# A change to a kernel

A Trainium2 kernel in Tile. Each change is traced through the code before it is run; then its result is given, and at the end why.

## The inputs

From the reference program:

~~~python
D_MODEL = 1024
BATCH = 1
SEQ = 1024
DEPTH = 2
HEAD_DIM = 64
N_HEADS_TOTAL = D_MODEL // HEAD_DIM
N_MEM_HEADS = 4
N_MIX_HEADS = N_HEADS_TOTAL - N_MEM_HEADS
D_MIX = N_MIX_HEADS * HEAD_DIM
D_MEMQ = N_MEM_HEADS * HEAD_DIM
MEM_TOKENS = 256
D_FF = 2816
CONV_WIDTH = 3
ROPE_THETA = 10000.0
Q_BLOCK = 128
DILATED_BRANCHES = ((128, 1), (512, 4), (2048, 16))
N_MIXERS = 2
N_A_LAYERS = (DEPTH + 1) // 2
N_B_LAYERS = DEPTH // 2
FOX_IN = 3 * D_MIX + N_MIX_HEADS + D_MEMQ
DIL_IN = 3 * D_MIX + D_MEMQ
NORM_EPS = 1e-6
NEG = -1e30
kernel_name = 'hybrid_fox_dilated_memory_convffn'
_drawn_inputs = setup_inputs
def setup_inputs(seed: int = 0) -> dict:
    key = jax.random.key(seed)
    ks = jax.random.split(key, 16)
    f32 = jnp.float32
    nrm = lambda k, shape, scale: jax.random.normal(k, shape, f32) * scale
    forget_bias_init = 3.0
    return {
        'x': nrm(ks[0], (BATCH, SEQ, D_MODEL), 1.0),
        'mem': nrm(ks[1], (BATCH, MEM_TOKENS, D_MODEL), 1.0),
        'norm_mix': 1.0 + nrm(ks[2], (DEPTH, D_MODEL), 0.1),
        'norm_mem': 1.0 + nrm(ks[3], (DEPTH, D_MODEL), 0.1),
        'norm_ffn': 1.0 + nrm(ks[4], (DEPTH, D_MODEL), 0.1),
        'w_in_fox': nrm(ks[5], (N_A_LAYERS, D_MODEL, FOX_IN), D_MODEL ** -0.5),
        'b_forget': forget_bias_init + nrm(ks[6], (N_A_LAYERS, N_MIX_HEADS), 0.5),
        'w_in_dil': nrm(ks[7], (N_B_LAYERS, D_MODEL, DIL_IN), D_MODEL ** -0.5),
        'w_mem_kv': nrm(ks[8], (DEPTH, D_MODEL, 2 * D_MEMQ), D_MODEL ** -0.5),
        'w_out': nrm(ks[9], (DEPTH, D_MODEL, D_MODEL), D_MODEL ** -0.5),
        'w_up': nrm(ks[10], (DEPTH, D_MODEL, 2 * D_FF), D_MODEL ** -0.5),
        'conv_w': nrm(ks[11], (DEPTH, CONV_WIDTH, 2 * D_FF), CONV_WIDTH ** -0.5),
        'conv_b': nrm(ks[12], (DEPTH, 2 * D_FF), 0.02),
        'w_down': nrm(ks[13], (DEPTH, D_FF, D_MODEL), D_FF ** -0.5),
        'norm_final': 1.0 + nrm(ks[14], (D_MODEL,), 0.1),
    }
def setup_inputs(seed=0):
    import zlib
    import numpy as np
    out = dict(_drawn_inputs(seed))
    spreads = {}
    factors = {'norm_mem': 4.923, 'conv_b': 2.773}
    for name, (base, spread) in spreads.items():
        noise = np.random.default_rng([zlib.crc32(name.encode()), seed]).standard_normal(out[name].shape)
        drawn = base * np.exp(spread * noise) if base else spread * noise
        out[name] = __import__('jax').numpy.asarray(drawn.astype(out[name].dtype))
    for name, factor in factors.items():
        out[name] = (out[name] * factor).astype(out[name].dtype)
    return out
~~~

## The kernel

This version passes the check below. Parts that the changes do not touch are left out, as marked.

~~~python
import itertools
import concourse.bass as bass
from concourse import mybir
from concourse._compat import with_exitstack
F32 = mybir.dt.float32
R32 = mybir.dt.float32r
BF16 = mybir.dt.bfloat16
AF = mybir.ActivationFunctionType
ALU = mybir.AluOpType
AX = mybir.AxisListType
P = 128
T = 1024
KD = 8
NT = T // P
HT = 512
MT = 256
NMIX = 12
NPAIR = NMIX // 2
FFC = 22
GROUPS = [4, 4, 4, 4, 2, 4]
EPS = 1e-6
WC = 512
BIG = 3.0e38
@with_exitstack
def trunk(ctx, tc, a, out):
    nc = tc.nc
    sb = ctx.enter_context(tc.tile_pool(name="sb", bufs=1))
    pp = ctx.enter_context(tc.tile_pool(name="ps", bufs=1, space=bass.MemoryType.PSUM))
    dram = ctx.enter_context(tc.tile_pool(name="dram", bufs=1, space=bass.MemoryType.DRAM))
    def big(name, dt=R32):
        return sb.tile([P, 8, 2 * P], dt, tag="v", name=name, bufs=3)
    def qk(name, dt=R32):
        return sb.tile([P, T], dt, tag="qk", name=name, bufs=10)
    def ptt(name, shape, dt=R32):
        return sb.tile(shape, dt, tag="pt", name=name, bufs=6)
    def yt(name):
        return sb.tile([P, T], F32, tag="P", name=name, bufs=3)
    def tab(name):
        return sb.tile([P, T], F32, tag="tab", name=name, bufs=3)
    def sqt(name, dt=F32):
        return sb.tile([P, HT], dt, tag="sq", name=name, bufs=5)
    def small(name, w=4, tag="m", bufs=8):
        return sb.tile([P, w], F32, tag=tag, name=name, bufs=bufs)
    PS = pp.tile([P, 8, HT], F32, name="PS")
    BANKS = {"s": (0, 1, 2), "tp": (3, 4), "p": (5, 6), "o": (7,)}
    rot = {}
    busy = set()
    def bank_of(key, ids):
        while True:
            rot[key] = rot.get(key, -1) + 1
            b = ids[rot[key] % len(ids)]
            if b not in busy:
                rot["last"] = b
                return PS[:, b, :]
    def bank(tag):
        return bank_of(tag, BANKS[tag])
    def psp():
        return bank("p")
    ident = sb.tile([P, P], F32, name="ident")
    ones = sb.tile([P, P], F32, name="ones")
    identb = sb.tile([P, P], BF16, name="identb")
    trim = sb.tile([P, P], BF16, name="trim")
    gains = sb.tile([P, 7, KD], F32, name="gains")
    mhalf = sb.tile([P, 4], F32, name="mhalf")
    nc.vector.memset(ones, 1.0)
    nc.vector.memset(mhalf, -0.5)
    warm = small("warm")
    nc.scalar.activation(warm, mhalf, AF.Square)
    nc.scalar.dma_start(gains, a["gains"])
    nc.scalar.dma_start(ident, a["c_ident"])
    nc.scalar.dma_start(identb, a["c_identb"])
    nc.scalar.dma_start(trim, a["c_trim"])
    o_scr = [[dram.tile([P, T], F32, name=f"oscr{l}_{c}") for c in range(KD)] for l in range(2)]
    h_scr = [[dram.tile([P, HT], F32, name=f"hscr{c}_{h}") for h in range(2)] for c in range(KD)]
    hf_scr = [[[dram.tile([P, HT], F32, name=f"hfscr{l}_{c}_{h}") for h in range(2)] for c in range(KD)]
              for l in range(2)]
    g_scr = [[dram.tile([P, T], F32, name=f"gscr{l}_{j}") for j in range(FFC)] for l in range(2)]
    c_scr = dram.tile([NMIX, T], F32, name="cscr")
    def move(dst, src):
        nc.sync.dma_start(dst.bitcast(F32) if dst.dtype == R32 else dst,
                          src.bitcast(F32) if src.dtype == R32 else src)
    def load_w(src, cols=1024, home=None):
        hi = home("whi", [P, 1024]) if home else sb.tile([P, 1024], R32, tag="whi", name="whi", bufs=3)
        lo = home("wlo", [P, 1024]) if home else sb.tile([P, 1024], R32, tag="wlo", name="wlo", bufs=3)
        if isinstance(src, list):
            ends = list(itertools.accumulate(x.shape[-1] for x in src))
            parts = [(x, slice(e - x.shape[-1], e)) for x, e in zip(src, ends)]
        else:
            if len(src.shape) == 3:
                src = src.rearrange("p k n -> p (k n)")
            ws = [slice(c0, min(cols, c0 + WC)) for c0 in range(0, cols, WC)]
            parts = [(src[:, w], w) for w in ws]
        for part, w in parts:
            n = w.stop - w.start
            raw = sb.tile([P, WC], F32, tag="wraw", name="wraw", bufs=4)
            nc.sync.dma_start(raw[:, :n], part)
            nc.scalar.copy(hi[:, w], raw[:, :n])
            nc.gpsimd.tensor_tensor(lo[:, w], raw[:, :n], hi[:, w].bitcast(F32), op=ALU.subtract)
        return hi, lo
    def x_tiles(half):
        return (sb.tile([P, KD, HT], R32, tag=f"xh{half}", name=f"xh{half}"),
                sb.tile([P, KD, HT], R32, tag=f"xl{half}", name=f"xl{half}"))
    def norm_rb(acc, psum, n=4):
        return list(norm_stages(acc, psum, n))[-1]
    def norm_stages(acc, psum, n=4):
        st = psum()
        for t in range(n):
            nc.tensor.matmul(st[:, t:t + 1], lhsT=acc[:, t * P:(t + 1) * P], rhs=ones[:, 0:1], start=True, stop=True)
        ms = small("nms")
        nc.vector.tensor_scalar(ms[:, :n], st[:, :n], 1.0 / T, EPS, op0=ALU.mult, op1=ALU.add)
        rs = small("nrs")
        nc.gpsimd.tensor_tensor(rs[:, :n], ms[:, :n], mhalf[:, :n], op=ALU.pow)
        dg = sqt("dg").rearrange("p (n q) -> p n q", n=4)
        nc.vector.tensor_tensor(dg[:, :n, :], ident.unsqueeze(1).to_broadcast([P, n, P]),
                                rs[:, :n].unsqueeze(2).to_broadcast([P, n, P]), op=ALU.mult)
        yield None
        rb = psum()
        nc.tensor.matmul(rb[:, :n * P], lhsT=ones, rhs=dg[:, :n, :], start=True, stop=True)
        yield rb
    def square_acc(acc, h, first, sq=None):
        w = h.shape[-1]
        if first:
            nc.scalar.activation(acc[:, :w], h, AF.Square)
            return
        sq = (sq or sqt)("sq")
        nc.scalar.activation(sq[:, :w], h, AF.Square)
        nc.vector.tensor_tensor(acc[:, :w], acc[:, :w], sq[:, :w], op=ALU.add)
    def norm_split(h_k, rb, gi, hi, lo):
        for k in range(KD):
            w = h_k(k).shape[-1]
            xn = sqt("xn")
            nc.vector.scalar_tensor_tensor(xn[:, :w], h_k(k), gains[:, gi, k:k + 1], rb[:, :w],
                                           op0=ALU.mult, op1=ALU.mult)
            nc.scalar.copy(hi(k), xn[:, :w])
            eng = nc.gpsimd if k % 2 else nc.vector
            eng.tensor_tensor(lo(k), xn[:, :w], hi(k).bitcast(F32), op=ALU.subtract)
    def mm3g(ps, whi, wlo, xhi, xlo, nk, cost=0, first=True, last=True):
        b = rot.get("last")
        busy.add(b)
        for k in range(nk):
            nc.tensor.matmul(ps, lhsT=whi(k), rhs=xhi(k), start=(first and k == 0), stop=False)
            nc.tensor.matmul(ps, lhsT=whi(k), rhs=xlo(k), start=False, stop=False)
            nc.tensor.matmul(ps, lhsT=wlo(k), rhs=xhi(k), start=False, stop=(last and k == nk - 1))
            yield 3 * cost
        busy.discard(b)
    def run(g):
        for _ in g:
            pass
    def mm3(*args):
        run(mm3g(*args))
    def cols(w, n=P):
        return lambda k: w[:, k * n:(k + 1) * n]
    def put_v(dst, ps):
        s = ps.rearrange("p (h d) -> p h d", h=2)
        f = dst.rearrange("p h (s d) -> p (h s) d", s=2)
        dh = f[:, 0::3, :]
        nc.scalar.copy(dh, s)
        nc.vector.tensor_tensor(f[:, 1:3, :], s, dh.bitcast(F32), op=ALU.subtract)
    def mem_norm(l):
        four = lambda t: t.rearrange("p (k t) -> p k t", k=4)
        mh = [four(qk(f"mh{i}") if l == 0 else ptt(f"mh{i}", [P, T])) for i in range(2)]
        ml = [four(sb.tile([P, T], R32, tag="tab", name=f"ml{i}", bufs=3)) for i in range(2)]
        macc = sqt("macc")
        def rows(k):
            t = sqt("mT").rearrange("p (k t) -> p k t", k=2)
            nc.sync.dma_start(t, a["memT"][:, k:k + 2, :])
            return t
        for k in range(0, KD, 2):
            t = rows(k)
            for x in range(2):
                square_acc(macc, t[:, x, :], k + x == 0)
        yield
        for rb in norm_stages(macc, psp, 2):
            yield
        mhk, mlk = (lambda k: mh[k // 4][:, k % 4, :]), (lambda k: ml[k // 4][:, k % 4, :])
        for k in range(0, KD, 2):
            t = rows(k)
            for x in range(2):
                nc.vector.scalar_tensor_tensor(t[:, x, :], t[:, x, :], gains[:, 3 * l + 1, k + x:k + x + 1], rb[:, :MT],
                                               op0=ALU.mult, op1=ALU.mult)
            hi, lo = (m[k // 4][:, k % 4:k % 4 + 2, :] for m in (mh, ml))
            nc.scalar.copy(hi, t)
            (nc.gpsimd if k % 4 else nc.vector).tensor_tensor(lo, t, hi.bitcast(F32), op=ALU.subtract)
        MEM[l] = mhk, mlk
    def mem_kv(l, mhk, mlk, kms, vm):
        for c in range(2):
            hi, lo = load_w(a["wkm"][l, c])
            ps = psp()
            mm3(ps[:, :MT], cols(hi), cols(lo), mhk, mlk, KD)
            t = sqt("kmn", R32).rearrange("p (x t) -> p x t", x=2)
            nc.scalar.copy(t[:, 0, :], ps[:, :MT])
            nc.vector.tensor_tensor(t[:, 1, :], ps[:, :MT], t[:, 0, :].bitcast(F32), op=ALU.subtract)
            for half in range(2):
                src = t[half * 64:half * 64 + 64, :, :]
                move(kms[c][0:64, :, half, :], src)
                move(kms[c][64:128, :, half, :], src)
            yield
        ps = [bank("s") for _ in range(2)]
        for i in range(2):
            hi, lo = load_w(a["wvm"][l, i])
            for t in range(2):
                ts_ = slice(t * P, (t + 1) * P)
                mm3(ps[t][:, :256], lambda k: mhk(4 * i + k)[:, ts_], lambda k: mlk(4 * i + k)[:, ts_],
                    cols(hi, 256), cols(lo, 256), 4, 0, i == 0, i == 1)
            yield
        for t in range(2):
            for pr in range(2):
                put_v(vm[:, t, 2 * pr:2 * pr + 2, :], ps[t][:, pr * P:(pr + 1) * P])
    X = [None, None]
    MEM = {}
    NEXT = []
    O = {}
    H = {}
    HC = {}
    PART = {}
    KORD = list(range(NPAIR - 2)) + [NPAIR, NPAIR + 1, NPAIR - 2, NPAIR - 1]
    def h_tiles(half):
        if half == 0:
            t = [big("h0", F32).rearrange("p a b -> p (a b)").rearrange("p (n t) -> p n t", n=4) for _ in range(2)]
            H[0] = lambda n: t[n // 4][:, n % 4, :]
            HC[0] = lambda c: t[c // 2][:, 2 * (c % 2):2 * (c % 2) + 2, :]
        else:
            t = big("h1", F32).rearrange("p a b -> p (a b)").rearrange("p (n t) -> p n t", n=4)
            u = [yt("h1").rearrange("p (n t) -> p n t", n=2) for _ in range(2)]
            H[1] = lambda n: t[:, n, :] if n < 4 else u[n // 2 - 2][:, n % 2, :]
            HC[1] = lambda c: t[:, 2 * c:2 * c + 2, :] if c < 2 else u[c - 2]
    def load_h(l, n, half, dst=None):
        nc.sync.dma_start((dst or H[half])(n), a["xT"][:, n, half * HT:half * HT + HT] if l == 0 else h_scr[n][half])
    def load_o(l, half):
        if (l, half) in O:
            return O[l, half]
        oh, ol = O[l, half] = x_tiles(half)
        for c in KORD[:-1]:
            raw = sqt("oraw")
            nc.sync.dma_start(raw, o_scr[l][c][:, half * HT:half * HT + HT])
            nc.scalar.copy(oh[:, c, :], raw)
            nc.gpsimd.tensor_tensor(ol[:, c, :], raw, oh[:, c, :].bitcast(F32), op=ALU.subtract)
        return oh, ol
    def residual(ps, n, half, src=None):
        nc.vector.tensor_tensor(H[half](n), (src or H[half])(n), ps, op=ALU.add)
    def x_split(half, rb, gi):
        X[half] = x_tiles(half)
        xh, xl = X[half]
        norm_split(H[half], rb, gi, lambda k: xh[:, k, :], lambda k: xl[:, k, :])
    def out_rest(l, half, acc, psum, order):
        oh, ol = O[l, half]
        late = None
        whole = [n for kind, n in order if kind == "c"]
        ws = {whole[0]: load_w(a["wo"][l, whole[0]])}
        wl = load_w(a["wol"][l])
        yield
        for i, (kind, n) in enumerate(order):
            if kind == "f":
                hi, lo, ks = *wl, [(NPAIR - 1, n)]
            else:
                m = whole.index(n) + 1
# ... lines 257 to 272 left out
    TS = {}
    def t_tile(i):
        if i < 4:
            t = sb.tile([P, 2, 4, HT], R32, tag=("xh0", "xl0", "xh1", "xl1")[i], name=f"t{i}")
            TS[i] = lambda x, c: t[:, x, 2 * c:2 * c + 2, :]
        else:
            us = []
            for u in range(4):
                tag, n = (("qk", 10), (("whi", "wlo")[u % 2], 3), (("whi", "wlo", "tab", "tab")[u], 3))[i - 4]
                us.append(sb.tile([P, T], R32, tag=tag, name=f"t{i}", bufs=n).rearrange("p (k t) -> p k t", k=2))
            TS[i] = lambda x, c: us[2 * x + c]
        return TS[i]
    def t_k(i, x):
        return lambda k: TS[i](x, k // 2)[:, k % 2, :]
    def quarter(r, h, c):
        return HC[h](2 * r + c)
    SUM = {}
    def t_sum(i, c, a0, a1, op, dst=None):
        SUM[i, c] = yt("tsum").rearrange("p (k t) -> p k t", k=2) if dst is None else dst
        nc.vector.tensor_tensor(SUM[i, c], a0, a1, op=op)
    def t_cast(i, c):
        t = TS[i] if i in TS else t_tile(i)
        nc.scalar.copy(t(0, c), SUM[i, c])
    def t_rest(i, c):
        nc.vector.tensor_tensor(TS[i](1, c), SUM[i, c], TS[i](0, c).bitcast(F32), op=ALU.subtract)
    def norm_in_place(l, half, rb, order):
        for k in order:
            nc.vector.scalar_tensor_tensor(H[half](k), H[half](k), gains[:, 3 * l + 2, k:k + 1], rb,
                                           op0=ALU.mult, op1=ALU.mult)
    RB = {}
    def up_x0(l):
        TS.clear()
        for c in range(2):
            norm_in_place(l, 0, RB[l], (2 * c, 2 * c + 1))
            SUM[0, c] = quarter(0, 0, c)
            t_cast(0, c)
        yield
        for c in range(2):
            t_rest(0, c)
            yield
        norm_in_place(l, 0, RB[l], (4, 5))
        for c in range(2):
            t_sum(1, c, quarter(1, 0, c), quarter(0, 0, c), ALU.subtract)
            t_cast(1, c)
            if c == 0:
                norm_in_place(l, 0, RB[l], (6, 7))
            yield
            t_rest(1, c)
            yield
    def attention_phase(l):
        with tc.manual_schedule(engines={mybir.EngineType.PE}):
            if l == 0:
                z = small("z", NT * NMIX, "z", 1).rearrange("p (t h) -> p t h", t=NT)
                bfb = small("bfb", NMIX, "bfb", 1)
                nc.scalar.dma_start(bfb, a["bf"])
            vts = {}
            def proj_v(g):
                wf = (l == 0 and g == 0)
                n = 268 if wf else 256
                kb = 3 if wf else 4
                hl, tiles = [], []
                def half_of(half):
                    if half == 0:
                        if wf:
                            hl.extend(load_w(a["wvf"][:, 3 * i:min(3 * i + 3, KD), :], cols=n * min(3, KD - 3 * i))
                                      for i in range(3))
                        else:
                            hl.extend(load_w(a[f"wv{l}"][g, i]) for i in range(2))
                        tiles.extend(big("vt").rearrange("p t (h d) -> p t h d", h=2) for _ in range(2))
                        vts[2 * g], vts[2 * g + 1] = tiles
                    xh, xl = X[half]
                    for tt in range(4):
                        t = 4 * half + tt
                        ts_ = slice(tt * P, tt * P + P)
                        ps = psp()
                        yield from mm3g(ps[:, :n], lambda k: xh[:, k, ts_], lambda k: xl[:, k, ts_],
                                        lambda k: hl[k // kb][0][:, (k % kb) * n:(k % kb) * n + n],
                                        lambda k: hl[k // kb][1][:, (k % kb) * n:(k % kb) * n + n], KD, 113)
                        if wf:
                            nc.vector.tensor_tensor(z[:, t, :], ps[:, 256:268], bfb, op=ALU.add)
                        for pr in range(2):
                            put_v(tiles[pr][:, t, :, :], ps[:, pr * P:(pr + 1) * P])
                return half_of(0), half_of(1)
            def proj_fm(hl, half, rope):
                hi, lo = hl
                hs = slice(half * HT, half * HT + HT)
                xh, xl = X[half]
                ps = psp()
                yield from mm3g(ps, cols(hi), cols(lo), lambda k: xh[:, k, :], lambda k: xl[:, k, :], KD, 216)
                if not rope:
                    return ps, nc.vector
                q, qr, qs = sqt("ropeq"), sqt("roper"), sqt("ropeqs")
                nc.scalar.copy(qr, ps)
                nc.vector.tensor_tensor(q, ps, ropec[:, hs], op=ALU.mult)
                for b in range(4):
                    nc.sync.dma_start(qs[32 * b:32 * b + 32, :], qr[32 * (b ^ 1):32 * (b ^ 1) + 32, :])
                nc.gpsimd.tensor_tensor(qs, qs, ropes[:, hs], op=ALU.mult)
                nc.vector.tensor_tensor(q, q, qs, op=ALU.add)
                return q, nc.gpsimd
            def proj_q(wi, half, dst, rope):
                if half == 0:
                    dst["w" + str(wi)] = load_w(a[f"wq{l}"][wi])
                    dst["q"] = qk("qa"), qk("qb")
                src, eng = yield from proj_fm(dst["w" + str(wi)], half, rope)
                hs = slice(half * HT, half * HT + HT)
                for i, t in enumerate(dst["q"]):
                    r, o = slice(64 * i, 64 * i + 64), slice(64 - 64 * i, 128 - 64 * i)
                    nc.scalar.copy(t[r, hs], src[r, :])
                    eng.tensor_tensor(t[o, hs], src[r, :], t[r, hs].bitcast(F32), op=ALU.subtract)
            def proj_k(wi, half, dst, rope):
                if half == 0:
                    dst["w" + str(wi)] = load_w(a[f"wq{l}"][wi])
                    dst["k"], dst["kl"] = (qk("ka"), qk("kb")), (qk("kla"), qk("klb"))
                src, eng = yield from proj_fm(dst["w" + str(wi)], half, rope)
                hs = slice(half * HT, half * HT + HT)
                for i, (t, u) in enumerate(zip(dst["k"], dst["kl"])):
                    r, o = slice(64 * i, 64 * i + 64), slice(64 - 64 * i, 128 - 64 * i)
                    nc.scalar.copy(t[r, hs], src[r, :])
                    move(t[o, hs], t[r, hs])
                    eng.tensor_tensor(u[r, hs], src[r, :], t[r, hs].bitcast(F32), op=ALU.subtract)
                    move(u[o, hs], u[r, hs])
            ops = {p: {} for p in range(NPAIR)}
            def pair_q(p, half):
                return proj_q(2 + 2 * p, half, ops[p], l == 1)
            def pair_k(p, half):
                return proj_k(3 + 2 * p, half, ops[p], l == 1)
            def scores(y, m, qst, kst, klt, i, nk, bias, tri):
                qs = slice(i * P, (i + 1) * P)
                npc = (nk + HT - 1) // HT
                for pc in range(npc):
                    c0, c1 = pc * HT, min(nk, pc * HT + HT)
                    s = bank("s")
                    mask = tri and pc == npc - 1
                    sw = s[:, :c1 - c0]
                    nc.tensor.matmul(sw, lhsT=qst[:, qs], rhs=kst[:, c0:c1], start=True, stop=False)
                    nc.tensor.matmul(sw, lhsT=qst[:, qs], rhs=klt[:, c0:c1], start=False, stop=not mask)
                    if mask:
                        nc.tensor.matmul(s[:, c1 - c0 - P:c1 - c0], lhsT=identb, rhs=trim, start=False, stop=True)
# ... lines 411 to 418 left out
            def transpose_p(y, j0, nj, ph, pl):
                tp = bank("tp").rearrange("p (j q) -> p j q", j=4)
                for jj in range(nj):
                    j = j0 + jj
                    nc.tensor.transpose(tp[:, jj, :], y[:, j * P:(j + 1) * P], ident)
                nc.scalar.copy(ph, tp[:, :nj, :])
                nc.vector.tensor_tensor(pl, tp[:, :nj, :], ph.bitcast(F32), op=ALU.subtract)
            def fold(o, odd, c, half):
                rows = slice(64, 128) if odd else slice(0, 64)
                other = slice(0, 64) if odd else slice(64, 128)
                t = sqt("fold")
                nc.scalar.copy(t[rows, :], o[other, :])
                nc.vector.tensor_tensor(t[rows, :], o[rows, :], t[rows, :], op=ALU.add)
                if c == NPAIR - 1:
                    oh, ol = load_o(l, half)
                    nc.scalar.copy(oh[rows, c, :], t[rows, :])
                    nc.vector.tensor_tensor(ol[rows, c, :], t[rows, :], oh[rows, c, :].bitcast(F32), op=ALU.subtract)
                    return
                nc.sync.dma_start(o_scr[l][c][rows, half * HT:half * HT + HT], t[rows, :])
            def new_m():
                return small("m")
            def mem_attn(qms, kms, vm, fill):
                ys, pts = {}, {}
                seq = [(c, hh, i) for c in range(2) for hh in range(2) for i in range(NT // 2)]
                D = 1
                for s in range(len(seq) + D + 1):
# ... lines 445 to 486 left out
                    fill.go(.3)
            def out_part(half, rows):
                oh, ol = load_o(l, half)
                if half == 0:
# ... lines 491 to 503 left out
            def out_last():
                acc = sqt("acc")
                order = [("c", 6)] + [("f", n) for n in range(6)] + [("c", 7)]
                yield from out_rest(l, 0, acc, lambda: bank_of("fin", (0, 1, 2)), order)
                for rb in norm_stages(acc, psp):
                    if rb is not None:
                        RB[l] = rb
                    yield
            def forget():
# ... lines 513 to 530 left out
                for half in range(2):
                    ps = psp()
                    nt = 4 * half + 4
                    for t in range(nt):
                        c0 = max(t * P - half * HT, 0)
                        g0 = half * HT + c0 - t * P
                        nc.tensor.matmul(ps[:NMIX, c0:HT], lhsT=lf[:, t * NMIX:(t + 1) * NMIX],
                                         rhs=cu[:, g0:g0 + HT - c0], start=(t == 0), stop=(t == nt - 1))
                    nc.scalar.copy(crow[:NMIX, half * HT:half * HT + HT], ps[:NMIX, :])
                nc.sync.dma_start(c_scr, crow[:NMIX, :])
            class Fill:
                def __init__(self):
                    self.q, self.now, self.credit, self.rate = [], 0, 0.0, 0.0
                def add(self, gen, cst, dl, early=-1000, name=None):
                    self.q.append([gen, cst, dl, early, name])
                def at(self, now):
                    self.now, cum, self.rate = now, 0.0, 0.0
                    for it in self.q:
                        if it[3] > now:
                            break
                        cum += it[1]
                        self.rate = max(self.rate, cum / max(it[2] - now, 0.5))
                    self.credit = min(self.credit, 0.0)
                def go(self, frac):
                    self.credit += self.rate * frac
                    while self.credit > 0 and self.q and self.q[0][3] <= self.now:
                        self.step()
                def step(self):
                    cst = next(self.q[0][0], None)
                    if cst is None:
                        self.q.pop(0)
                    else:
                        self.credit -= cst
                        self.q[0][1] -= cst
                def need(self, name):
                    while any(it[4] == name for it in self.q):
                        self.step()
                def drain(self):
                    while self.q:
                        self.step()
            def x_load(half):
                hs = slice(half * HT, half * HT + HT)
                xs = []
                for k in range(0, KD, 2):
                    t = yt("xT") if half and k < 4 else ptt("xT", [P, T], F32)
                    t = t.rearrange("p (k t) -> p k t", k=2)
                    xs.append(t)
                    for kk in range(2):
                        nc.sync.dma_start(t[:, kk, :], a["xT"][:, k + kk, hs])
                return xs
            def x_norm(half, xs):
                acc = sqt("xacc")
                for k in range(KD):
                    square_acc(acc, xs[k // 2][:, k % 2, :], k == 0,
                               lambda name: sb.tile([P, HT], F32, tag="v", name=name, bufs=3))
                yield
                for rb in norm_stages(acc, psp):
                    yield
                X[half] = x_tiles(half)
                xh, xl = X[half]
                norm_split(lambda k: xs[k // 2][:, k % 2, :], rb, 0, lambda k: xh[:, k, :], lambda k: xl[:, k, :])
            none = iter(())
            xn = [none, none]
            if l == 0:
                run(mem_norm(0))
                xn[0] = x_norm(0, x_load(0))
                next(xn[0])
            vk = big("vk").rearrange("p a b -> p (a b)")
            km = yt("km").bitcast(R32)
            kms = [k.rearrange("p (x h t) -> p x h t", x=2, h=2) for k in (vk[:, T:], km)]
            vm = vk[:, :T].rearrange("p (t h d) -> p t h d", t=2, h=4)
            nx = NEXT[0] if l else none
            for i, _ in enumerate(mem_kv(l, *MEM[l], kms, vm)):
                if i:
                    next(xn[0], None)
                next(nx, None)
            run(nx)
            qmd = [{}, {}]
            for half in range(2):
                if l == 0 and half == 0:
                    xn[1] = x_norm(1, x_load(1))
                    next(xn[1])
                for c in range(2):
                    run(proj_q(c, half, qmd[c], False))
                    next(xn[1], None)
                run(xn[1])
            qms = [d["q"] for d in qmd]
            if l == 1:
                ropec, ropes, toep = tab("ropec"), tab("ropes"), tab("toep")
                nc.sync.dma_start(ropec, a["c_ropec"])
                nc.sync.dma_start(ropes, a["c_ropes"])
                nc.sync.dma_start(toep, a["c_toep"])
            fill = Fill()
            QK, V, OP = 24 * 216, 96 * 113, 21 * 216
            v0 = proj_v(0)
# ... lines 626 to 635 left out
            else:
# ... lines 637 to 640 left out
                fill.add(v0[1], V, 6, name=("vb", 0))
            mem_attn(qms, kms, vm, fill)
            while len(fill.q) > l:
                fill.step()
# ... lines 645 to 656 left out
            fill.add(out_part(1, 4), 4 * OP, 98, 84, "o1")
            seq = [(p, hh, i) for p in range(NPAIR) for hh in range(2) for i in range(NT)]
            st = {}
            D = 2
            def emit_s(s):
# ... lines 662 to 675 left out
            def emit_t(s):
                p, hh, i = seq[s]
                y = st.pop(("y", s))
                iw = slice((i % 2) * P, (i % 2 + 1) * P)
                for jb in range(i // 4 + 1):
                    key = ("pt", s // 2, jb)
                    if key not in st:
                        st[key] = (ptt("pth", [P, 4, MT]), ptt("ptl", [P, 4, MT]))
                    ph, pl = st[key]
                    nj = min(4, i + 1 - 4 * jb)
                    transpose_p(y, 4 * jb, nj, ph[:, :nj, iw], pl[:, :nj, iw])
# ... lines 687 to 702 left out
            LAST = len(seq) - 5 + D + 1
# ... lines 704 to 740 left out
    def qk_set(name, shape):
        return qk(name)
    def ffn_phase(l):
        with tc.manual_schedule(engines={mybir.EngineType.PE}):
            ffn(l)
    def ffn(l):
        ALL = (5, 6, 7, 0, 3, 1, 4, 2)
        TURN = (4, 5, 6, 7, 0, 1, 2, 3)
        cw = small("cw", 2 * FFC * 4, "cw", 1).rearrange("p (c j) -> p c j", j=4)
        nc.sync.dma_start(cw, a["cw"][:, l])
        V, G = nc.vector, nc.gpsimd
        A, R = {}, {}
        sets = itertools.cycle([ptt] * 3 + [qk_set] * 3)
        two = lambda t: t.rearrange("p (q n) -> p q n", q=2)
        def w_set():
            home = next(sets)
            return two(home("ahi", [P, 1024])), two(home("alo", [P, 1024]))
        def w_raw(j):
            if j < 2:
                r0, r1 = two(tab("araw")), two(tab("araw"))
            else:
                r = big("araw", F32).rearrange("p a b -> p (a b)").rearrange("p (q n) -> p q n", q=4)
                r0, r1 = r[:, 0:2, :], r[:, 2:4, :]
            for t, m, r in ((r0[:, 0, :], 1, 1), (r1[:, 0, :], 1, 0), (r0[:, 1, :], 0, 0), (r1[:, 1, :], 0, 1)):
                nc.sync.dma_start(t, a["wu"][l, 2 * j + m, :, r * WC:r * WC + WC])
            R[j] = r0, r1
            A[j] = {}
        def w_split(j, part, eng):
            src, (hi, lo), ms = R[j, part]
            nc.scalar.copy(hi, src)
            eng.tensor_tensor(lo, src, hi.bitcast(F32), op=ALU.subtract)
        def w_alpha(j):
            r0, r1 = R[j]
            s = two(yt("asum") if j == 1 else tab("asum"))
            V.tensor_tensor(s, r0, r1, op=ALU.add)
            h, lo = w_set()
            A[j][2], A[j][5] = ((h[:, i, :], lo[:, i, :]) for i in range(2))
            return s, h, lo
        def w_beta(j):
            h, lo = w_set()
            A[j][4], A[j][3] = ((h[:, i, :], lo[:, i, :]) for i in range(2))
            return R[j][0], h, lo
        def w_delta(j):
            r0, r1 = R[j]
            for i in range(2):
                V.tensor_tensor(r1[:, i, :], r1[:, i, :], r0[:, 1 - i, :], op=ALU.subtract)
            h, lo = w_set()
            A[j][6], A[j][7] = ((h[:, i, :], lo[:, i, :]) for i in range(2))
            return r1, h, lo
        def w_gamma(j):
            r0, _ = R[j]
            V.tensor_tensor(r0[:, 1, :], r0[:, 1, :], r0[:, 0, :], op=ALU.add)
            h, lo = (sb.tile([P, WC], R32, tag="wraw", name="adia", bufs=4) for _ in range(2))
            A[j][1] = h, lo
            return r0[:, 1, :], h, lo
        def cast(o):
            nc.scalar.copy(o[1], o[0])
        def rest(o, eng):
            eng.tensor_tensor(o[2], o[0], o[1].bitcast(F32), op=ALU.subtract)
        def prep(j, fs, eng):
            for f in fs:
                o = f(j)
                cast(o)
                rest(o, eng)
        XI = {2: 0, 4: 1, 3: 2, 5: 3, 1: 4, 6: 5, 7: 6}
        S = {}
        def product(j, m, b):
            w, x = A[j][m], XI[m]
            mm3(PS[:, b, :], cols(w[0]), cols(w[1]), t_k(x, 0), t_k(x, 1), 4)
            S[j, m] = PS[:, b, :]
        def s_copy(j, m):
            S[j, "s", m] = sqt("s")
            nc.scalar.copy(S[j, "s", m], S[j, m])
        def s_diff(j):
            S[j, "d"] = sqt("d")
            G.tensor_tensor(S[j, "d"], S[j, "s", 3], S[j, "s", 2], op=ALU.subtract)
        def s_e(j):
            V.tensor_tensor(S[j, "d"], S[j, 1], S[j, "d"], op=ALU.add)
        def u21(j):
            V.tensor_tensor(S[j, 4], S[j, 4], S[j, "s", 2], op=ALU.add)
        def u12(j):
            V.tensor_tensor(S[j, 5], S[j, 5], S[j, "s", 3], op=ALU.add)
        def u22(j):
            V.tensor_tensor(S[j, 6], S[j, 6], S[j, "d"], op=ALU.add)
        def g_1(j):
            V.tensor_tensor(S[j, "s", 2], S[j, 4], S[j, "d"], op=ALU.add)
        def g_2(j):
            V.tensor_tensor(S[j, "s", 2], S[j, "s", 2], S[j, 5], op=ALU.subtract)
        def u11(j):
            V.tensor_tensor(S[j, 7], S[j, 7], S[j, "s", 2], op=ALU.add)
        CV = {}
        def conv_a(j, s, b):
            u = PS[:, b + 2 - 2 * s:b + 4 - 2 * s, :].rearrange("p a t -> p (a t)")
            w = lambda i: cw[:, 2 * j + s, i:i + 1]
            t = yt("cv")
            CV[j, s] = t, u, w
            nc.scalar.activation(t, u, AF.Identity, bias=w(3), scale=w(2))
        def conv_d(j, s, d):
            t, u, w = CV[j, s]
            V.scalar_tensor_tensor(t[:, d:], u[:, :T - d], w(2 - d), t[:, d:], op0=ALU.mult, op1=ALU.add)
        def silu(j):
            t = CV[j, 1][0]
            nc.scalar.activation(t, t, AF.Silu)
        def gated(j):
            v, g = CV[j, 0][0], CV[j, 1][0]
            G.tensor_tensor(v, v, g, op=ALU.mult)
            nc.sync.dma_start(g_scr[l][j], v)
        def whole(j, b):
            conv_a(j, 1, b)
            conv_d(j, 1, 1)
            conv_d(j, 1, 2)
            silu(j)
            conv_a(j, 0, b)
            conv_d(j, 0, 1)
            conv_d(j, 0, 2)
            gated(j)
        def s_less(j):
            S[j, "d"] = S[j, "s", 2]
            G.tensor_tensor(S[j, "d"], S[j, "s", 3], S[j, "s", 2], op=ALU.subtract)
        def g_0(j):
            S[j, "s", 2] = S[j, "s", 3]
        acc = sqt("acc")
# ... lines 863 to 1070 left out
        def g_split(k, half, t):
            raw = sqt("graw")
            nc.sync.dma_start(raw, g_scr[l][k][:, half * HT:half * HT + HT])
            nc.scalar.copy(t[:, 0, :], raw)
            nc.vector.tensor_tensor(t[:, 1, :], raw, t[:, 0, :].bitcast(F32), op=ALU.subtract)
            return t
        g1 = []
        def g1_tile(k):
            if k < 8:
                if k % 4 == 0:
                    g1.append(sb.tile([P, 4, 2, HT], R32, tag=("xh1", "xl1")[k // 4], name="g1"))
                return g1[k // 4][:, k % 4, :, :]
            two = lambda t: t.rearrange("p (x t) -> p x t", x=2)
            if k < 18:
                return two(qk("g1"))
            return two(sb.tile([P, T], R32, tag=("whi", "wlo")[k % 2], name="g1", bufs=3))
# ... lines 1087 to 1089 left out
        for gi, G in enumerate(GROUPS):
            b0, nb = base[gi], 8 // G
            gt = sb.tile([P, 4, 2, HT], R32, tag=("xh0", "xl0")[gi % 2], name="g0")
            for k in range(G):
                g_split(b0 + k, 0, gt[:, k, :, :])
            for b in range(G):
                hi, lo = load_w(a["wd"][l, b0 + b], home=ptt)
                for i in range(nb * G):
                    n, k = b * nb + i // G, i % G
                    w = slice(i * P, i * P + P)
                    first, end = (gi == 0 and k == 0), (gi == len(GROUPS) - 1 and k == G - 1)
                    nc.tensor.matmul(bks[n], lhsT=hi[:, w], rhs=gt[:, k, 0, :], start=first, stop=False)
                    nc.tensor.matmul(bks[n], lhsT=hi[:, w], rhs=gt[:, k, 1, :], start=False, stop=False)
                    nc.tensor.matmul(bks[n], lhsT=lo[:, w], rhs=gt[:, k, 0, :], start=False, stop=end)
            for k in range(G):
                G1.append(g_split(b0 + k, 1, g1_tile(b0 + k)))
            if gi == 4:
                h_tiles(0)
                for n in range(KD):
                    nc.sync.dma_start(H[0](n), hf_scr[l][n][0])
        def finish(n, half, ps, acc):
            residual(ps, n, half)
            square_acc(acc, H[half](n), n == 0)
            if l == 0:
                nc.sync.dma_start(h_scr[n][half], H[half](n))
        def after(half, acc):
            for rb in norm_stages(acc, psp if half else lambda: bank_of("after", (2, 3))):
                yield
            if l == 0:
                x_split(half, rb, 3)
                return
            for k in range(KD):
                nc.vector.scalar_tensor_tensor(H[half](k), H[half](k), gains[:, 6, k:k + 1], rb, op0=ALU.mult, op1=ALU.mult)
                nc.sync.dma_start(out[:, k, half * HT:half * HT + HT], H[half](k))
        acc = sqt("acc")
        for n in range(KD):
            finish(n, 0, bks[n], acc)
        nx = after(0, acc)
        acc = sqt("acc")
        mn = mem_norm(1) if l == 0 else iter(())
        rot["turn"] = -1
        for n in range(KD):
            ps = bank_of("turn", TURN)
            open_ = rot["last"]
            busy.add(open_)
            for b in range(0, len(GROUPS), 2):
                src = []
                for gi in (b, b + 1):
                    G = GROUPS[gi]
                    o = (n % (8 // G)) * G * P
                    src.append(a["wd"][l, base[gi] + n // (8 // G), :, o:o + G * P])
                hi, lo = load_w(src, home=ptt)
                for k in range(GROUPS[b] + GROUPS[b + 1]):
                    e = base[b] + k
                    w, g = slice(k * P, k * P + P), G1[e]
                    nc.tensor.matmul(ps, lhsT=hi[:, w], rhs=g[:, 0, :], start=(e == 0), stop=False)
                    nc.tensor.matmul(ps, lhsT=hi[:, w], rhs=g[:, 1, :], start=False, stop=False)
                    nc.tensor.matmul(ps, lhsT=lo[:, w], rhs=g[:, 0, :], start=False, stop=(e == FFC - 1))
                if (n, b) in ((0, 4), (1, 0), (1, 2)):
                    next(nx, None)
                if (n, b) in ((2, 4), (4, 2), (5, 0), (5, 2)):
                    next(mn, None)
                if (n, b) == (0, 0):
                    h_tiles(1)
                    for i in range(KD):
                        nc.sync.dma_start(H[1](i), hf_scr[l][i][1])
            busy.discard(open_)
            finish(n, 1, ps, acc)
        nx = after(1, acc)
        if l == 0:
            NEXT.append(nx)
        else:
            run(nx)
    for l in range(2):
        attention_phase(l)
        ffn_phase(l)
def _layouts(i):
# ... lines 1167 to 1170 left out
    def fm(w, n):
        return w.reshape(KD, P, n, P).transpose(2, 1, 0, 3).reshape(n, P, KD * P)
    def nat(w):
        n = w.shape[1]
        return w.reshape(2, 4, P, n).transpose(0, 2, 1, 3).reshape(2, P, 4 * n)
    r = {}
    r["xT"] = c(f["x"][0].T.reshape(KD, P, T).transpose(1, 0, 2))
    r["memT"] = c(f["mem"][0].T.reshape(KD, P, MT).transpose(1, 0, 2))
    for l, w in ((0, f["w_in_fox"][0]), (1, f["w_in_dil"][0])):
        q, k, v, qm = w[:, 0:768], w[:, 768:1536], w[:, 1536:2304], w[:, -256:]
# ... lines 1181 to 1187 left out
    kv = f["w_mem_kv"]
    r["wkm"] = c(np.stack([fm(kv[l][:, :256], 2) for l in range(2)], 0))
    r["wvm"] = c(np.stack([nat(kv[l][:, 256:]) for l in range(2)], 0))
    r["wo"] = c(np.stack([fm(f["w_out"][l], 8) for l in range(2)], 0))
# ... lines 1192 to 1226 left out
def kernel(**inputs):
# ... lines 1228 to 1233 left out
    for name, v in _layouts(inputs).items():
        arrays[f"in_{name}"] = v
        args[name] = nc.dram_tensor(f"in_{name}", v.shape, mybir.dt.from_np(v.dtype), kind="ExternalInput").ap()
    out = nc.dram_tensor("out_0", (P, KD, T), F32, kind="ExternalOutput").ap()
# ... lines 1238 to 1243 left out
~~~

## The check

Each version is built for the chip and then run in the instruction-level simulator with its race detector on. The run must end, and the outputs must be finite and agree with the reference within bounds. A version can fail by a data race, a semaphore race, a deadlock, NaN or inf, wrong values, a read of memory that it has not written, or a refusal by the build. The simulator fills memory that was never written with NaN and refuses most reads of bytes that still belong to an earlier tile. Tile gives a tile its slot at its first write; tiles of one tag take their slots in the order in which the code first writes them, while other ready work may be reordered; a deadlock over slots is found when the kernel is built.

## Change 1, to the kernel above

~~~diff
--- before.py
+++ after.py
@@ -100,15 +100,13 @@
     def x_tiles(half):
         return (sb.tile([P, KD, HT], R32, tag=f"xh{half}", name=f"xh{half}"),
                 sb.tile([P, KD, HT], R32, tag=f"xl{half}", name=f"xl{half}"))
-    def norm_rb(acc, psum, n=4):
-        return list(norm_stages(acc, psum, n))[-1]
-    def norm_stages(acc, psum, n=4):
+    def norm_stages(acc, psum, n=4, keep=None):
         st = psum()
         for t in range(n):
             nc.tensor.matmul(st[:, t:t + 1], lhsT=acc[:, t * P:(t + 1) * P], rhs=ones[:, 0:1], start=True, stop=True)
         ms = small("nms")
         nc.vector.tensor_scalar(ms[:, :n], st[:, :n], 1.0 / T, EPS, op0=ALU.mult, op1=ALU.add)
-        rs = small("nrs")
+        rs = keep if keep is not None else small("nrs")
         nc.gpsimd.tensor_tensor(rs[:, :n], ms[:, :n], mhalf[:, :n], op=ALU.pow)
         dg = sqt("dg").rearrange("p (n q) -> p n q", n=4)
         nc.vector.tensor_tensor(dg[:, :n, :], ident.unsqueeze(1).to_broadcast([P, n, P]),
@@ -150,51 +148,59 @@
         run(mm3g(*args))
     def cols(w, n=P):
         return lambda k: w[:, k * n:(k + 1) * n]
-    def put_v(dst, ps):
+    def put_v(dst, ps, scale=None):
         s = ps.rearrange("p (h d) -> p h d", h=2)
         f = dst.rearrange("p h (s d) -> p (h s) d", s=2)
         dh = f[:, 0::3, :]
-        nc.scalar.copy(dh, s)
-        nc.vector.tensor_tensor(f[:, 1:3, :], s, dh.bitcast(F32), op=ALU.subtract)
-    def mem_norm(l):
+        if scale is None:
+            nc.scalar.copy(dh, s)
+            nc.vector.tensor_tensor(f[:, 1:3, :], s, dh.bitcast(F32), op=ALU.subtract)
+        else:
+            nc.scalar.activation(dh, s, AF.Copy, scale=scale)
+            nc.vector.scalar_tensor_tensor(f[:, 1:3, :], s, scale, dh.bitcast(F32), op0=ALU.mult, op1=ALU.subtract)
+    def gain_split(h, g, hi, lo, eng):
+        nc.scalar.activation(hi, h, AF.Copy, scale=g)
+        eng.scalar_tensor_tensor(lo, h, g, hi.bitcast(F32), op0=ALU.mult, op1=ALU.subtract)
+    rbm = sb.tile([P, MT], F32, name="rbm")
+    rsm = small("rsm", 2, "rsm", 1)
+    def mem_rows():
+        ts = []
+        for k in range(0, KD, 2):
+            t = sqt("mT").rearrange("p (k t) -> p k t", k=2)
+            nc.sync.dma_start(t, a["memT"][:, k:k + 2, :])
+            ts.append(t)
+        return ts
+    def mem_split(l, ts):
         four = lambda t: t.rearrange("p (k t) -> p k t", k=4)
         mh = [four(qk(f"mh{i}") if l == 0 else ptt(f"mh{i}", [P, T])) for i in range(2)]
         ml = [four(sb.tile([P, T], R32, tag="tab", name=f"ml{i}", bufs=3)) for i in range(2)]
-        macc = sqt("macc")
-        def rows(k):
-            t = sqt("mT").rearrange("p (k t) -> p k t", k=2)
-            nc.sync.dma_start(t, a["memT"][:, k:k + 2, :])
-            return t
-        for k in range(0, KD, 2):
-            t = rows(k)
-            for x in range(2):
-                square_acc(macc, t[:, x, :], k + x == 0)
-        yield
-        for rb in norm_stages(macc, psp, 2):
+        mhk, mlk = (lambda k: mh[k // 4][:, k % 4, :]), (lambda k: ml[k // 4][:, k % 4, :])
+        for k in range(KD):
+            gain_split(ts[k // 2][:, k % 2, :], gains[:, 3 * l + 1, k:k + 1], mhk(k), mlk(k), nc.vector)
+        MEM[l] = mhk, mlk
+    def mem_stats(ts):
+        macc = sb.tile([P, HT], F32, tag="v", name="macc", bufs=3)
+        for k in range(KD):
+            square_acc(macc[:, :MT], ts[k // 2][:, k % 2, :], k == 0,
+                       lambda name: sb.tile([P, HT], F32, tag="v", name=name, bufs=3))
+        for rb in norm_stages(macc, psp, 2, rsm):
             yield
-        mhk, mlk = (lambda k: mh[k // 4][:, k % 4, :]), (lambda k: ml[k // 4][:, k % 4, :])
-        for k in range(0, KD, 2):
-            t = rows(k)
-            for x in range(2):
-                nc.vector.scalar_tensor_tensor(t[:, x, :], t[:, x, :], gains[:, 3 * l + 1, k + x:k + x + 1], rb[:, :MT],
-                                               op0=ALU.mult, op1=ALU.mult)
-            hi, lo = (m[k // 4][:, k % 4:k % 4 + 2, :] for m in (mh, ml))
-            nc.scalar.copy(hi, t)
-            (nc.gpsimd if k % 4 else nc.vector).tensor_tensor(lo, t, hi.bitcast(F32), op=ALU.subtract)
-        MEM[l] = mhk, mlk
-    def mem_kv(l, mhk, mlk, kms, vm):
+        nc.scalar.copy(rbm, rb[:, :MT])
+    def mem_kv(l, mhk, mlk, kms, vm, wk=None):
         for c in range(2):
-            hi, lo = load_w(a["wkm"][l, c])
+            hi, lo = wk[c] if wk else load_w(a["wkm"][l, c])
             ps = psp()
             mm3(ps[:, :MT], cols(hi), cols(lo), mhk, mlk, KD)
+            yield
+            f = sqt("kmf")[:, :MT]
             t = sqt("kmn", R32).rearrange("p (x t) -> p x t", x=2)
-            nc.scalar.copy(t[:, 0, :], ps[:, :MT])
-            nc.vector.tensor_tensor(t[:, 1, :], ps[:, :MT], t[:, 0, :].bitcast(F32), op=ALU.subtract)
+            nc.vector.tensor_tensor(f, ps[:, :MT], rbm, op=ALU.mult)
+            nc.scalar.copy(t[:, 0, :], f)
+            nc.vector.tensor_tensor(t[:, 1, :], f, t[:, 0, :].bitcast(F32), op=ALU.subtract)
             for half in range(2):
                 src = t[half * 64:half * 64 + 64, :, :]
                 move(kms[c][0:64, :, half, :], src)
                 move(kms[c][64:128, :, half, :], src)
-            yield
         ps = [bank("s") for _ in range(2)]
         for i in range(2):
             hi, lo = load_w(a["wvm"][l, i])
@@ -205,7 +211,7 @@
             yield
         for t in range(2):
             for pr in range(2):
-                put_v(vm[:, t, 2 * pr:2 * pr + 2, :], ps[t][:, pr * P:(pr + 1) * P])
+                put_v(vm[:, t, 2 * pr:2 * pr + 2, :], ps[t][:, pr * P:(pr + 1) * P], rsm[:, t:t + 1])
     X = [None, None]
     MEM = {}
     NEXT = []
@@ -323,6 +329,8 @@
         with tc.manual_schedule(engines={mybir.EngineType.PE}):
             if l == 0:
                 z = small("z", NT * NMIX, "z", 1).rearrange("p (t h) -> p t h", t=NT)
+                rsx = small("rsx", NT, "rsx", 1)
+                rbx = tab("rbx")
                 bfb = small("bfb", NMIX, "bfb", 1)
                 nc.scalar.dma_start(bfb, a["bf"])
             vts = {}
@@ -349,9 +357,10 @@
                                         lambda k: hl[k // kb][0][:, (k % kb) * n:(k % kb) * n + n],
                                         lambda k: hl[k // kb][1][:, (k % kb) * n:(k % kb) * n + n], KD, 113)
                         if wf:
-                            nc.vector.tensor_tensor(z[:, t, :], ps[:, 256:268], bfb, op=ALU.add)
+                            nc.vector.scalar_tensor_tensor(z[:, t, :], ps[:, 256:268], rsx[:, t:t + 1], bfb,
+                                                           op0=ALU.mult, op1=ALU.add)
                         for pr in range(2):
-                            put_v(tiles[pr][:, t, :, :], ps[:, pr * P:(pr + 1) * P])
+                            put_v(tiles[pr][:, t, :, :], ps[:, pr * P:(pr + 1) * P], None if l else rsx[:, t:t + 1])
                 return half_of(0), half_of(1)
             def proj_fm(hl, half, rope):
                 hi, lo = hl
@@ -359,6 +368,10 @@
                 xh, xl = X[half]
                 ps = psp()
                 yield from mm3g(ps, cols(hi), cols(lo), lambda k: xh[:, k, :], lambda k: xl[:, k, :], KD, 216)
+                if l == 0:
+                    q = sqt("qs")
+                    nc.vector.tensor_tensor(q, ps, rbx[:, hs], op=ALU.mult)
+                    return q, nc.gpsimd
                 if not rope:
                     return ps, nc.vector
                 q, qr, qs = sqt("ropeq"), sqt("roper"), sqt("ropeqs")
@@ -578,42 +591,58 @@
                     for kk in range(2):
                         nc.sync.dma_start(t[:, kk, :], a["xT"][:, k + kk, hs])
                 return xs
-            def x_norm(half, xs):
-                acc = sqt("xacc")
+            def x_gain(half, xs):
+                X[half] = x_tiles(half)
+                xh, xl = X[half]
+                for k in range(KD):
+                    gain_split(xs[k // 2][:, k % 2, :], gains[:, 0, k:k + 1], xh[:, k, :], xl[:, k, :],
+                               nc.vector)
+            def x_stats(half, xs):
+                acc = sb.tile([P, HT], F32, tag="v", name="xacc", bufs=3)
                 for k in range(KD):
                     square_acc(acc, xs[k // 2][:, k % 2, :], k == 0,
                                lambda name: sb.tile([P, HT], F32, tag="v", name=name, bufs=3))
-                yield
-                for rb in norm_stages(acc, psp):
+                for rb in norm_stages(acc, psp, 4, rsx[:, 4 * half:4 * half + 4]):
                     yield
-                X[half] = x_tiles(half)
-                xh, xl = X[half]
-                norm_split(lambda k: xs[k // 2][:, k % 2, :], rb, 0, lambda k: xh[:, k, :], lambda k: xl[:, k, :])
+                nc.scalar.copy(rbx[:, half * HT:half * HT + HT], rb)
             none = iter(())
-            xn = [none, none]
+            st, wk = [none, none], None
             if l == 0:
-                run(mem_norm(0))
-                xn[0] = x_norm(0, x_load(0))
-                next(xn[0])
+                mt = mem_rows()
+                wk = [load_w(a["wkm"][l, c]) for c in range(2)]
+                xs = [x_load(0), None]
+                mem_split(0, mt)
+                ms = mem_stats(mt)
+                next(ms)
             vk = big("vk").rearrange("p a b -> p (a b)")
             km = yt("km").bitcast(R32)
             kms = [k.rearrange("p (x h t) -> p x h t", x=2, h=2) for k in (vk[:, T:], km)]
             vm = vk[:, :T].rearrange("p (t h d) -> p t h d", t=2, h=4)
             nx = NEXT[0] if l else none
-            for i, _ in enumerate(mem_kv(l, *MEM[l], kms, vm)):
-                if i:
-                    next(xn[0], None)
+            for i, _ in enumerate(mem_kv(l, *MEM[l], kms, vm, wk)):
+                if l == 0:
+                    if i == 0:
+                        run(ms)
+                        x_gain(0, xs[0])
+                    elif i == 1:
+                        st[0] = x_stats(0, xs[0])
+                        next(st[0])
+                    elif i == 2:
+                        xs[1] = x_load(1)
                 next(nx, None)
             run(nx)
             qmd = [{}, {}]
             for half in range(2):
-                if l == 0 and half == 0:
-                    xn[1] = x_norm(1, x_load(1))
-                    next(xn[1])
                 for c in range(2):
-                    run(proj_q(c, half, qmd[c], False))
-                    next(xn[1], None)
-                run(xn[1])
+                    g = proj_q(c, half, qmd[c], False)
+                    if l == 0 and half == 0 and c == 0:
+                        for _ in range(KD):
+                            next(g)
+                        run(st[0])
+                        x_gain(1, xs[1])
+                        st[1] = x_stats(1, xs[1])
+                    run(g)
+                    next(st[1], None)
             qms = [d["q"] for d in qmd]
             if l == 1:
                 ropec, ropes, toep = tab("ropec"), tab("ropes"), tab("toep")
@@ -1126,7 +1155,7 @@
             finish(n, 0, bks[n], acc)
         nx = after(0, acc)
         acc = sqt("acc")
-        mn = mem_norm(1) if l == 0 else iter(())
+        mt = []
         rot["turn"] = -1
         for n in range(KD):
             ps = bank_of("turn", TURN)
@@ -1147,8 +1176,10 @@
                     nc.tensor.matmul(ps, lhsT=lo[:, w], rhs=g[:, 0, :], start=False, stop=(e == FFC - 1))
                 if (n, b) in ((0, 4), (1, 0), (1, 2)):
                     next(nx, None)
-                if (n, b) in ((2, 4), (4, 2), (5, 0), (5, 2)):
-                    next(mn, None)
+                if l == 0 and (n, b) == (2, 4):
+                    mt = mem_rows()
+                if l == 0 and (n, b) == (5, 0):
+                    mem_split(1, mt)
                 if (n, b) == (0, 0):
                     h_tiles(1)
                     for i in range(KD):
~~~

### Trace

1. Hunks in order.
 - `norm_rb` goes; `norm_stages` gains `keep`, so `rs` may land in a given tile.
 - `put_v` gains `scale`, a [P,1] operand for ACT and DVE.
 - `gain_split`, `rbm` [P,256] and `rsm` [P,2] are new. `mem_norm` becomes `mem_rows` (four `mT` on tag "sq"), `mem_split` (qk or pt, tab) and `mem_stats` (tag "v").
 - `mem_kv` takes `wk`, yields before it evacuates `ps`, and adds `kmf` on "sq".
 - `rsx` [P,8] and `rbx` (tag "tab", [P,1024]) are new at l=0. `z`, `put_v` and `proj_fm` scale by them.
 - `x_norm` becomes `x_gain` and `x_stats`; the driver loops at l=0 are rewritten.
 - `ffn` calls `mem_rows` at (2,4) and `mem_split` at (5,0).

2. Operands. `nc.scalar.activation(hi, h, AF.Copy, scale=g)` has a [128,1] fp32 SBUF scale, which the Trainium skill allows for ACTIVATE. `nc.vector.scalar_tensor_tensor(f[:, 1:3, :], s, scale, dh...)` has one PSUM tensor input, `s`, and `dh` in SBUF, so the one-PSUM-tensor limit of VectorE holds. In `proj_fm` the returned `q` is in SBUF, so `nc.gpsimd` may read it. Legal.

3. Does "sq" (5 slots) hold? Four `mT` stay live through `mem_split` and the squares in `mem_stats`; `dg` takes the fifth. `macc` and its squares moved to "v". `kmf` follows once an `mT` is finished, and no `mT` reader comes after `mem_stats`' first step. At l=1, `acc`, `dg`, `kmf`, `kmn` make four. This closes.

4. Tag "v" (3 slots): `macc` and two rotating squares come first. `vk` is first written by the move after yield 0, when `macc` has been read by the `st` matmuls. At yield 1 come `xacc` and one square at a time, beside `vk`: three at most with progress. `macc[:, :MT]` is all that `n=2` reads. Closed.

5. PSUM "p" banks (5,6). `mem_stats` first step takes 5. `mem_kv` c=0 takes 6 and yields unevacuated. `run(ms)` takes 5 for `rb` and copies it to `rbm`. c=0 is then evacuated from 6. c=1 takes 6, and `x_stats(0)` takes 5 at yield 1. No pending result is overwritten. `rbm` is written by `run(ms)` at i=0, before the resumed `nc.vector.tensor_tensor(f, ps[:, :MT], rbm, ...)`. Closed.

6. The partly run `proj_q`: eight `next(g)` stop at the eighth yield of `mm3g`, with its bank still in `busy`. `run(st[0])` therefore takes the other bank for `rb`, and copies it with `nc.scalar.copy(rbx[:, 0:512], rb)`. The finishing `run(g)` then reads `rbx[:, 0:512]`. Half 0 of `rbx` is written before its first reader.

7. Who writes `rbx[:, 512:1024]`, and when? Only the last line of `x_stats(1)`, `nc.scalar.copy(rbx[:, half * HT:half * HT + HT], rb)`, does. Count the suspensions: `norm_stages` yields `None` after `dg`, then yields `rb`, and `x_stats` yields once for each. The copy runs only on the third `next`. The loop in order:
 - half 0, c=0: `st[1] = x_stats(1, xs[1])` creates the generator without running it. `run(g)`, then next 1: squares, `st` matmuls, `rs` into `rsx[:, 4:8]`, `dg`.
 - half 0, c=1: `run(g)`, then next 2: the `rb` matmul, suspended at the yield.
 - half 1, c=0: `run(g)` goes through `proj_fm` with `hs = slice(512, 1024)` and emits `nc.vector.tensor_tensor(q, ps, rbx[:, hs], op=ALU.mult)`. Only afterwards comes next 3, which emits the copy.
 - half 1, c=1: reads after the copy.

8. Can something else force the copy first? The removed `run(xn[1])` at the end of each half used to drain the generator; nothing replaces it. The dependency tracker follows code order, so the copy becomes a write after that read, not its source. Reordering of ready work cannot help either: the copy must wait for the earlier-emitted reader. So the first mem-query projection of half 1 reads 2 KiB per partition of `rbx` that nothing has written under that name.

9. What lies there? "tab" has three slots. `ml0` and `ml1` are first written in `mem_split(0, mt)`, before `rbx`, and no other printed l=0 line before this takes a tab. If `rbx` takes the third slot, its upper half is never-written memory. If it takes a slot that an `ml` has released, the bytes are an earlier tile's. Either way the read is of bytes not written for this tile. If a read of never-written memory went through, NaN would spread to `q`, and so to `qa` and `qb`, but as a consequence of the read.

10. Remaining places. `rsx[:, 4:8]` is written at next 1, before `v0` half 1. `x_gain(1)` precedes half 1, so `X[1]` is ready. `wk` holds two of three "whi" slots, and `wvm` takes the third and then reuses. `xs[1]` takes two of the "P" slots beside `km`, and the last two of six "pt". In `ffn`, (5,0) follows (2,4), so `mt` is filled; four `mT` plus `acc` make five "sq" slots. The earlier `acc` and `dg` were consumed by (1,0) and the `xn` tiles by (1,2); `finish(3, ...)` and `finish(4, ...)` call `square_acc`, which needs an "sq" slot while four `mT` and `acc` are held.

11. That last point at l=0: `mem_rows` at (2,4) writes four `mT`, and `acc` is live past n=7, which is five of five. `finish(2, 1, ...)` next asks for `sqt("sq")` on the same tag. An `mT` frees only after `mem_split` at (5,0), later in code. `mem_split` itself needs only `mT`, "pt" and "tab" slots. The ACT and DVE work in it may be reordered ahead of the blocked square, provided the "pt" slots come free; but `load_w(..., home=ptt)` uses "pt" too, with PE order fixed. A slot deadlock here is possible, not settled by the printed lines.

12. Space: the growth is `rbm` 1 KiB plus two small tiles. Tiles in `forget` and others are unseen, so no total can be formed.

13. Weighing: the read in step 7 is certain on every schedule. The slot shortage of step 11 is only possible, though it would be met at build. The forecast is a read of unwritten memory, in `rbx[:, 512:1024]`, with NaN as the nearby alternative label and deadlock behind it.

Verdict before the run: it reads memory that it has not written, or goes out of bounds (chance of passing: 3 in 100).

### Result

The version read memory that it had not written, or went out of bounds.

~~~text
RuntimeError: Attempt to read data for sbuf tensor rbx_193 (id: 17) accessed memory that's uninitialized
~~~

## Trying a fix

Step 7 found it: the uninitialized `rbx_193` of the message is `rbx[:, 512:1024]`, read before the third `next` of `st[1]`. Finishing `x_stats(1)` between the halves is a repair; ending each half with `run(st[1])` restores the drain that step 8 misses.

~~~diff
--- before.py
+++ after.py
@@ -644,4 +644,5 @@
                     run(g)
                     next(st[1], None)
+                run(st[1])
             qms = [d["q"] for d in qmd]
             if l == 1:
~~~

After half 0, `st[1]` has emitted its `rb` matmul, so the drain emits only the copy into `rbx[:, 512:1024]`, ahead of every half 1 reader. At l=1 and after half 1 the generator is exhausted and nothing happens. No tile or bank is added, and `rb` is read before its bank rotates. The build already passed, so step 11's deadlock did not occur; the remaining risk is a fault in later code that the early stop hid. Chance of passing: 88 in 100.

The patched version passed the check.

The passing run confirms that the patch cures the fault: the drain between the halves lets every printed reader of `rbx` find its half written. It shows no second fault behind the first; the patched version was not run on a chip. The only order added puts the copy ahead of the half 1 projections, its intended place. No part of the change is given up, and the two `next(st[1], None)` calls of half 1 now do nothing.

## Why change 1 failed

The deciding rule comes from the code's generator order: statements after a generator's last yield are emitted only by the call that exhausts it, and a write emitted after a read waits for that read and cannot feed it. Before the change, `run(xn[1])` at the end of half 0 emitted the statements after the last `yield` of `x_norm(1)`, which wrote `X[1]`, before half 1 read it.

A chip would be harmed too: the c=0 memory queries of half 1 would be multiplied by leftover bytes instead of the norm factor (not run).

The trace in hindsight. Steps 7 and 8 decided it, and both hold. Step 9 left open whether the slot's upper half was never written or an earlier tile's; the message says uninitialized, which fits the third "tab" slot after `ml0` and `ml1`. The "sq" deadlock that step 11 calls possible did not occur: the failing version was built and reached the simulator, and the patched version passes with the same `mem_rows` at (2,4) and `mem_split` at (5,0). Step 12 formed no space total because lines are left out; both versions were built, so space sufficed.

To carry over. When a producer is a generator advanced by `next` between consumers, count its yields and check that the statement that writes each slice is emitted before that slice's first consumer.
